# A change to a kernel

A Trainium2 kernel in raw Bass. Each change is traced through the code before it is run; then its result is given, and at the end why.

## The inputs

From the reference program:

~~~python
D_MODEL = 2048
BATCH = 1
SEQ = 256
DEPTH = 1
DEC_BATCH = 8
DEC_SEQ = 4
PAST_LEN = 1024
PAGE_SIZE = 128
GLA_HEADS = 4
GLA_DK = D_MODEL // 16
GLA_DV = D_MODEL // 8
GLA_GATE_RANK = 16
GLA_TAU = 16.0
GLA_CHUNK = 32
FOX_HEADS = 8
FOX_DH = D_MODEL // 16
Q_BLOCK = 128
N_GROUPS = 4
EXPERTS_PER_GROUP = 4
N_EXPERTS = N_GROUPS * EXPERTS_PER_GROUP
TOP_K_IN_GROUP = 2
D_EXPERT = D_MODEL // 4
RMS_EPS = 1e-6
GLA_KW = GLA_HEADS * GLA_DK
GLA_VW = GLA_HEADS * GLA_DV
FOX_W = FOX_HEADS * FOX_DH
IN_SPLIT = (GLA_KW, GLA_KW, GLA_VW, GLA_VW, GLA_GATE_RANK, FOX_W, FOX_W, FOX_W, FOX_HEADS, D_MODEL, D_MODEL)
D_IN = sum(IN_SPLIT)
kernel_name = 'hybrid_gla_fox_hmoe_step'
~~~

The reference program's inputs, by name, type and shape:

~~~text
x_prompt: float32 [1, 256, 2048]
x_sample: float32 [8, 4, 2048]
cache_k: float32 [1, 80, 128, 8, 128]
cache_v: float32 [1, 80, 128, 8, 128]
cache_logf: float32 [1, 80, 128, 8]
state_gla: float32 [1, 8, 4, 128, 256]
page_table: int32 [8, 8]
c_prompt: float32 [1, 2048]
c_sample: float32 [8, 2048]
w_ada: float32 [1, 2048, 12288]
b_ada: float32 [1, 12288]
g_norm1: float32 [1, 2048]
g_norm2: float32 [1, 2048]
g_final: float32 [2048]
w_in: float32 [1, 2048, 10264]
w_a2: float32 [1, 16, 512]
b_a: float32 [1, 512]
b_f: float32 [1, 8]
g_gla_norm: float32 [1, 256]
w_up_a: float32 [1, 1024, 2048]
w_up_b: float32 [1, 1024, 2048]
w_out: float32 [1, 2048, 2048]
w_grp: float32 [1, 2048, 4]
b_grp: float32 [1, 4]
w_exp: float32 [1, 2048, 16]
b_exp: float32 [1, 16]
w_gate_e: float32 [1, 16, 2048, 512]
w_up_e: float32 [1, 16, 2048, 512]
w_down_e: float32 [1, 16, 512, 2048]
~~~

## The kernel

This version passes the check below. Parts that the changes do not touch are left out, as marked.

~~~python
from contextlib import ExitStack
import concourse.bass as bass
from concourse import mybir
ALU = mybir.AluOpType
ACT = mybir.ActivationFunctionType
AX = mybir.AxisListType
F32 = mybir.dt.float32
I32 = mybir.dt.int32
P = 128
D = 2048
KT = D // P
TP = 256
DB, DT = 8, 4
TS = DB * DT
T = TP + TS
NC = 1 + DB
H_A, DV = 4, 256
VB = DV // P
H_B = 8
PAST, PAGE = 1024, 128
NPG = PAST // PAGE
# ... lines 22 to 24 left out
TT = 96
# ... lines 26 to 30 left out
SCALE = float(P) ** -0.5
BIG = 1e30
N_SMALL = 10
# ... lines 34 to 38 left out
COL_GA = COL_FB + 8
COL_GB = COL_GA + D
# ... lines 41 to 54 stand in the diff
        "table_ready list_ready").split(),
}
def ds(i, n):
    return bass.ds(i, n)
def build(nc, io, out):
    with ExitStack() as ctx:
        made = {}
        def sem(name):
            if name not in made:
                made[name] = ctx.enter_context(nc.semaphore(name))
            return made[name]
        reached = {name: 0 for name in STEPS}
        def step(name):
            for engine, names in STEPS.items():
                if name in names:
                    return sem(engine), names.index(name) + 1
        def reach(name):
            s, n = step(name)
            engine = [e for e, names in STEPS.items() if name in names][0]
            assert n == reached[engine] + 1, name
            reached[engine] = n
            return s
        def sb(name, shape, dt=F32):
# ... lines 78 to 82 left out
        work2 = sb("work2", [P, 2976])
        ident = sb("ident", [P, P])
        ones = sb("ones", [P, P])
        fox_mask = sb("fox_mask", [P, P])
        new_mask = sb("new_mask", [P, TS])
        own_seq = sb("own_seq", [P, DB])
# ... lines 89 to 93 left out
        ms = sb("ms", [P, T])
        brow = sb("brow", [1, 20])
        bfc = sb("bfc", [H_B, 1])
        ptab = sb("ptab", [1, DB * NPG], I32)
        fT = sb("fT", [H_B, T])
        shifted = sb("shifted", [P, TS])
        wtab = sb("wtab", [1, 2 + NWIN], I32)
# ... lines 101 to 106 stand in the diff
            return ring[:, (s % SLOTS) * SLOT:(s % SLOTS + 1) * SLOT]
        def ztile(i, n=1):
            return z[:, i * T:(i + n) * T].rearrange("p (n t) -> p n t", t=T)
        qa, ka, va, ra = ztile(0, 4), ztile(4, 4), ztile(8, 8), ztile(16, 8)
        qb, kb, vb = ztile(24, 8), ztile(32, 8), ztile(40, 8)
        oaT, obT, mgT = ztile(0, 8), qb, ztile(8, 16)
# ... lines 113 to 151 left out
        w3 = z[:, 8 * T:24 * T]
        kbTok = w3[:, 0:2048].rearrange("p (c n) -> p c n", c=2)
        prob = w3[:, 2048:2048 + 768].rearrange("p (c n) -> p c n", c=2)
        probT = w3[:, 2816:2816 + 768].rearrange("p (c n) -> p c n", c=2)
        lfTok = w3[:, 3600:3600 + 24].rearrange("p (c n) -> p c n", c=3)
        st_p = w3[:, 3640:3640 + 16]
        kbS = work2[0:TS, 0:1024]
# ... lines 159 to 175 stand in the diff
        x2tok = z[:, 3 * D:6 * D].rearrange("p (c n) -> p c n", c=3)
        iota_pos = z[:, 13312:13312 + T]
        before = z[0:TT, 13600:13600 + TT]
        blank = z[0:W, 13696:13696 + 4 * NWIN].rearrange("p (w n) -> p w n", n=4)
        rt = work2[0:TT, 1024:2300]
        rrow = work2[0:1, 2300:2300 + NE * NWIN].rearrange("p (w e) -> p w e", e=NE)
        wrt = work2[:, 2480:2480 + KT * 20].rearrange("p (k n) -> p k n", n=20)
        entry = work2[0:TT, 2800:2800 + NT * 8].rearrange("p (c s n) -> p c s n", c=NT, s=2)
        pos_i = work2[0:TT, 2840:2840 + 2 * NT].bitcast(I32)
# ... lines 185 to 220 left out
            return 16 * (place(n) + 1)
        def used(n, turn):
# ... lines 223 to 228 stand in the diff
            sp.dma_start(c_in[0:1, :], io["c_prompt"]).then_inc(sem("c_loaded"), 16)
            sp.dma_start(c_in[1:NC, :], io["c_sample"]).then_inc(sem("c_loaded"), 16)
            def load(dst, src):
                sp.dma_start(dst, src).then_inc(sem("small_loaded"), 16)
            load(bada_rows, io["b_ada"].rearrange("a (r n) -> (a r) n", n=P))
            for n, name in enumerate(("g_norm1", "g_norm2")):
                load(vec_rows[n * 16:(n + 1) * 16, :], io[name].rearrange("a (r n) -> (a r) n", n=P))
            load(vec_rows[32:48, :], io["g_final"].rearrange("(r n) -> r n", n=P))
# ... lines 237 to 242 left out
            sp.dma_start(x_in[:, 0:2, :], io["x_prompt"].rearrange("a (c p) n -> p (a c) n", p=P)).then_inc(sem("x_loaded"), 16)
            sp.dma_start(x_in[0:TS, 2, :], io["x_sample"].rearrange("b t n -> (b t) n")).then_inc(sem("x_loaded"), 16)
# ... lines 245 to 268 left out
            def pages(b, s):
                name = ("cache_k", "cache_v")[s // 2]
                for n in range(4):
                    pg = sp.value_load(ptab[0:1, ds(b * NPG + (s % 2 * 4 + n), 1)], min_val=0, max_val=io["cache_k"].shape[1] - 1)
# ... lines 273 to 325 left out
            for half in range(2):
                sp.dma_start(listed[half * W:(half + 1) * W, :], entries.rearrange("(p w) n -> p (w n)", p=W)).then_inc(sem("listed"), 16)
# ... lines 328 to 346 left out
        def _(pool):
# ... lines 348 to 351 left out
            pool.memset(own_seq[:, :], 1.0)
# ... lines 353 to 356 left out
            pool.affine_select(out=ident[:, :], in_=ident[:, :], compare_op=ALU.not_equal, fill=1.0,
                               base=0, pattern=[[-1, P]], channel_multiplier=1).then_inc(sem("ident_ready"), 1)
            pool.affine_select(out=fox_mask[:, :], in_=fox_mask[:, :], compare_op=ALU.is_ge, fill=-BIG, base=0,
# ... lines 360 to 370 stand in the diff
                                   pattern=[[-DT, DB]], channel_multiplier=1)
                pool.drain()
                pool.affine_select(out=o, in_=o, compare_op=ALU.is_ge, fill=0.0, base=DT - 1,
                                   pattern=[[DT, DB]], channel_multiplier=-1)
                pool.drain()
            pool.iota(ramp[:, :], pattern=[[-1, 4]], base=4, channel_multiplier=0, allow_small_or_imprecise_dtypes=True)
            pool.drain()
            pool.sem_inc(sem("consts_ready"), 1)
            pool.wait_ge(*step("vec_turned"))
            with pool.Fori(0, 2) as i:
# ... lines 381 to 386 stand in the diff
            for n, b in enumerate(LEVELS):
                v = level_mask[:, n, :].rearrange("p (m two t) -> p m two t", two=2, t=b)[:, :, 1, :]
                pool.memset(v, 1.0)
                pool.drain()
                pool.affine_select(out=v, in_=v, compare_op=ALU.is_ge, fill=0.0, base=0,
                                   pattern=[[-2 * b, P // (2 * b)], [0, b]], channel_multiplier=1)
                pool.drain()
                pool.affine_select(out=v, in_=v, compare_op=ALU.is_ge, fill=0.0, base=b - 1,
                                   pattern=[[2 * b, P // (2 * b)], [0, b]], channel_multiplier=-1)
# ... lines 396 to 405 left out
            pool.dma_start(out["v_prompt"][0, 0].rearrange("(c p) h d -> p c (h d)", p=P), vbTok).then_inc(sem("kv_stored"), 16)
            pool.dma_start(out["k_sample"][0].rearrange("b t h d -> (b t) (h d)"), kbS).then_inc(sem("kv_stored"), 16)
# ... lines 408 to 415 stand in the diff
                pool.drain()
                pool.tensor_scalar(oaT[:, n, :], oaT[:, n, :], vcol[:, V_GG + n % 2:V_GG + n % 2 + 1], None, ALU.mult)
            pool.drain()
# ... lines 419 to 431 stand in the diff
                               pattern=[[1, TT]], channel_multiplier=-1)
            for s in range(4):
                pool.iota(entry[:, :, :, s], pattern=[[TT if s == 0 else 2 * TT, NT], [0 if s == 0 else 2 * T, 2]], base=1 if s == 3 else 0,
                          channel_multiplier=1 if s == 0 else 2, allow_small_or_imprecise_dtypes=True)
            pool.memset(blank, 0.0)
            pool.drain()
            for s in (2, 3):
                pool.iota(blank[:, :, s], pattern=[[0, NWIN]], base=4 * T + (s - 2), channel_multiplier=2, allow_small_or_imprecise_dtypes=True)
# ... lines 440 to 473 left out
        def _(pe):
            def mm(o, lhsT, rhs, start, stop, free=False):
                return nc.tensor.matmul(o, lhsT, rhs, start=start, stop=stop, skip_group_check=free)
# ... lines 477 to 480 left out
            def tr(o, i):
                n = i.shape[0]
                return nc.tensor.transpose(o, i, ident[0:n, 0:n])
# ... lines 484 to 500 left out
            pe.wait_ge(sem("small_loaded"), 16 * N_SMALL)
# ... lines 502 to 526 left out
            pe.wait_ge(sem("h1_ready"), 1)
            pe.wait_ge(sem("mod_ready"), 2)
            def win_round(i, late_too):
# ... lines 530 to 560 left out
                if late_too:
                    pe.wait_ge(sem("mod_ready"), i + 2)
                    turn(i + 2, 2, 6)
            with pe.Fori(0, 2) as i:
                win_round(i, True)
# ... lines 566 to 571 stand in the diff
            last.then_inc(reach("lra_fb_ready"), 1)
            pe.wait_ge(*step("lra_copied"))
# ... lines 574 to 578 left out
            last.then_inc(reach("za_ready"), 1)
# ... lines 580 to 595 left out
            pe.wait_ge(sem("mod_ready"), 5)
# ... lines 597 to 599 left out
            pe.wait_ge(*step("za_read"))
            for n in range(8):
                last = tr(ps[0:TS, n // 4, (n % 4) * P:(n % 4 + 1) * P], va[:, n, TP:T])
            last.then_inc(reach("va_turned"), 1)
            pe.wait_ge(*step("va_copied"))
# ... lines 605 to 729 left out
            pe.wait_ge(sem("fox_out"), H_B)
            for g in range(2):
                for c in range(4):
# ... lines 733 to 780 stand in the diff
                score(b, 2)
                score(b, 3)
# ... lines 783 to 811 stand in the diff
                            else:
# ... lines 813 to 819 stand in the diff
                sample_sequence(b, True)
            sample_sequence(DB - 1, False)
            pe.wait_ge(sem("o_all_ready"), DB + 1)
            for g in range(2):
                last = tr(ps[:, 0, g * P:(g + 1) * P], o_all[:, g, :])
# ... lines 825 to 842 left out
            pe.wait_ge(sem("merged"), 17)
# ... lines 844 to 959 left out
        def _(act):
            def f(o, i, func, **kw):
                return nc.scalar.activation(o, i, func, **kw)
            act.wait_ge(sem("w_small_clear"), 1)
            act.dma_start(w_small[:, :, 0:16], io["w_in"][0, :, COL_LRA:COL_LRA + 16].rearrange("(k p) n -> p k n", p=P)).then_inc(sem("w_small_loaded"), 16)
            act.dma_start(w_small[:, :, 32:40], io["w_in"][0, :, COL_FB:COL_FB + 8].rearrange("(k p) n -> p k n", p=P)).then_inc(sem("w_small_loaded"), 16)
# ... lines 966 to 970 left out
            act.wait_ge(*step("ms1_ready"))
            f(ms[:, :], ms[:, :], ACT.Sqrt).then_inc(reach("root1_ready"), 1)
            for j in range(2):
                act.wait_ge(sem("mod_summed"), j + 1)
                f(mod_row[:, j, :], ps[:, j, :], ACT.Copy).then_inc(sem("mod_row_ready"), 1)
            for k in range(KT):
                act.wait_ge(sem("h1_scaled"), k + 1)
                f(hT[:, k, 0:TP], hT[:, k, 0:TP], ACT.Identity, bias=modT[:, k, 0:1]).then_inc(sem("h1_shifted"), 1)
            def win_round(i, late_too):
                for n in range(1, 12, 2):
                    act.wait_ge(sem("win_tile"), i * 12 + (n + 1))
                    f(z[:, ds(i * (12 * T) + n * T, T)], ps[:, n % 6, 0:T], ACT.Copy).then_inc(sem("win_bank_free1"), 1)
                    if n == 11 and late_too:
                        act.wait_ge(sem("mod_summed"), i + 3)
                        act.wait_ge(sem("mod_turned"), i + 2)
                        f(mod_row[:, 2, :], ps[:, 7, :], ACT.Copy).then_inc(sem("mod_row_ready"), 1)
            with act.Fori(0, 2) as i:
                win_round(i, True)
            with act.Fori(2, 4) as i:
                win_round(i, False)
            act.wait_ge(*step("lra_fb_ready"))
            act.dma_start(wa2, io["w_a2"][0]).then_inc(sem("wa2_loaded"), 16)
            act.wait_ge(sem("za_abs"), 1)
            f(buf[0], buf[0], ACT.Exp, scale=-1.0).then_inc(reach("za_exp"), 1)
# ... lines 995 to 1001 stand in the diff
                f(mod_row[:, 2, :], ps[:, 7, :], ACT.Copy).then_inc(sem("mod_row_ready"), 1)
            copy_mod_row(4)
            for n, b in enumerate(LEVELS):
                act.wait_ge(sem("level_rel"), n + 1)
                tt = T if b <= 2 else TP
                for m, half in ((0, 1), (1, 0)):
                    v = level_pair(n)[m][:, :, 0:tt].rearrange("p h (n two t) -> p h n two t", two=2, t=b)[:, :, :, half, :]
                    last = f(v, v, ACT.Exp)
                last.then_inc(sem("level_exp"), 1)
            act.wait_ge(*step("decay_rel"))
            f(buf[2], buf[2], ACT.Exp)
            f(buf[3], buf[3], ACT.Exp)
            f(decay, decay, ACT.Exp).then_inc(reach("decay_exp"), 1)
# ... lines 1015 to 1020 left out
            act.wait_ge(sem("state_updated"), DB)
            f(sig8, ra, ACT.Sigmoid).then_inc(reach("ra_sig"), 1)
            for h in range(H_B):
# ... lines 1024 to 1026 left out
                for q in range(2):
                    lo, n = q * P, P * (q + 1)
                    last = f(prob[:, h % 2, lo:lo + n], ps[:, 1 + h % 2, lo:lo + n], ACT.Exp,
# ... lines 1030 to 1056 stand in the diff
            with act.Fori(0, 4) as g:
                for n in (0, 1, 2, 3, 8, 9, 10, 11):
                    act.wait_ge(sem("up_tile"), g * 16 + (n + 1))
                    m = n if n < 4 else n - 4
                    if n == 0:
                        act.wait_ge(sem("merged"), g * 4 + 1)
                    f(sig_ab[:, m, :], ps[:, n % 8, 0:T], ACT.Sigmoid).then_inc(sem("gate_sig"), 1)
            act.wait_ge(sem("merged"), 17)
            act.dma_start(wrt[:, :, 0:4], io["w_grp"][0].rearrange("(k p) n -> p k n", p=P)).then_inc(sem("router_loaded"), 16)
            act.dma_start(wrt[:, :, 4:20], io["w_exp"][0].rearrange("(k p) n -> p k n", p=P)).then_inc(sem("router_loaded"), 16)
# ... lines 1067 to 1070 left out
            f(ms[:, :], ms[:, :], ACT.Sqrt).then_inc(reach("root2_ready"), 1)
            for k in range(KT):
                act.wait_ge(sem("h2_scaled"), k + 1)
                f(hT[:, k, 0:TP], hT[:, k, 0:TP], ACT.Identity, bias=modT[:, 48 + k, 0:1]).then_inc(sem("h2_shifted"), 1)
            for n in range(12):
                act.wait_ge(sem("htok_turned"), n + 1)
                f(hTok[:, n // 4, (n % 4) * 512:(n % 4 + 1) * 512], ps[0:TT, 2 + n % 4, :], ACT.Copy).then_inc(sem("htok_copied"), 1)
            act.wait_ge(sem("rt_shifted"), 1)
            f(rt[:, 400:412], rt[:, 400:412], ACT.Exp).then_inc(sem("rt_exp"), 1)
            act.wait_ge(sem("rt_shifted"), 2)
            f(rt[:, 420:423], rt[:, 420:423], ACT.Exp).then_inc(sem("rt_exp"), 1)
            for n in range(12):
                t = P if n < 8 else TS
                act.wait_ge(sem("x2_turned"), n + 1)
                f(x2tok[0:t, n // 4, (n % 4) * 512:(n % 4 + 1) * 512], ps[0:t, 2 + n % 4, :], ACT.Copy).then_inc(sem("x2_turned_copied"), 1)
            for n in range(8):
                act.wait_ge(sem("gate_turned"), n + 1)
                o, t = (gate_p, P) if n < 4 else (gate_s, TS)
                f(o[:, (n % 4) * 512:(n % 4 + 1) * 512], ps[0:t, 2 + n % 4, :], ACT.Copy).then_inc(sem("gate_copied"), 1)
# ... lines 1090 to 1097 left out
            with act.Fori(0, windows) as it:
                act.wait_ge(*used(MOE + 2, it))
                act.wait_ge(*used(MOE + 3, it))
                f(sg, ps[0:W, 0, :], ACT.Sigmoid).then_inc(sem("sg_ready"), 1)
                copy_rows(it + 2)
            for c in range(3):
                n = P if c < 2 else TS
                act.wait_ge(sem("x3_ready"), c + 1)
                f(y_b[0:n, c, :], y_a[0:n, c, :], ACT.Square, accum_out=tok_ss[0:n, c:c + 1]).then_inc(sem("x3_squared"), 1)
                act.wait_ge(sem("x3_squared"), c + 1)
                f(tok_rs[0:n, c:c + 1], tok_ss[0:n, c:c + 1], ACT.Sqrt, scale=1.0 / D, bias=eps_col[0:n]).then_inc(sem("x3_root"), 1)
        @block.vector
        def _(v):
            def tt(o, a, b, op):
                return nc.vector.tensor_tensor(o, a, b, op)
            def tsc(o, a, s1, s2, op0, op1=None):
                return nc.vector.tensor_scalar(o, a, s1, s2, op0) if op1 is None else nc.vector.tensor_scalar(o, a, s1, s2, op0, op1)
            def stt(o, a, s, b, op0, op1):
                return nc.vector.scalar_tensor_tensor(out=o, in0=a, scalar=s, in1=b, op0=op0, op1=op1)
            def copy(o, a):
# ... lines 1118 to 1124 stand in the diff
            v.wait_ge(*step("c_sig_ready"))
            tt(c_in[0:NC, :], c_in[0:NC, :], c_sig[0:NC, :], ALU.mult).then_inc(reach("c_silu"), 1)
            nc.vector.memset(cT, 0.0)
            v.drain()
            v.wait_ge(*step("c_turned"))
            copy(cT[:, :, 0:NC], ps[:, 5, 0:KT * NC].rearrange("p (k c) -> p k c", c=NC)).then_inc(reach("cT_ready"), 1)
# ... lines 1131 to 1133 left out
            v.wait_ge(*step("ss1_ready"))
            tsc(ms[:, :], ps[:, 4, 0:T], 1.0 / D, EPS, ALU.mult, ALU.add).then_inc(reach("ms1_ready"), 1)
            v.wait_ge(*step("root1_ready"))
            nc.vector.reciprocal(rstd[:, :], ms[:, :])
            v.wait_ge(*step("vec_turned"))
            copy(vcol[:, 0:150], ps[:, 6, 0:150])
            v.drain()
            def add_bias(section, bank):
# ... lines 1142 to 1146 left out
                bias = vcol[:, at].rearrange("p (c t) -> p t c", c=4).unsqueeze(3).to_broadcast([P, 4, 4, NC])
                tt(o, s, bias, ALU.add).then_inc(sem("mod_ready"), 1)
            for j in range(2):
                add_bias(j, 3 + j)
            v.wait_ge(sem("mod_ready"), 2)
            def modulate(tag, shift, scale, gain):
# ... lines 1153 to 1164 left out
                for k in range(KT):
                    stt(hT[:, k, 0:TP], xT[:, k, 0:TP], mod_a[:, k, 0:1], rstd[:, 0:TP], ALU.mult, ALU.mult).then_inc(sem(f"{tag}_scaled"), 1)
            modulate("h1", 0, KT, V_G1)
            def win_round(i, late_too):
                for n in range(0, 12, 2):
                    v.wait_ge(sem("win_tile"), i * 12 + (n + 1))
                    copy(z[:, ds(i * (12 * T) + n * T, T)], ps[:, n % 6, 0:T]).then_inc(sem("win_bank_free0"), 1)
                if late_too:
                    add_bias(i + 2, 6)
            with v.Fori(0, 2) as i:
# ... lines 1175 to 1180 stand in the diff
            copy(lraT, ps[0:16, 6, 0:T]).then_inc(reach("lra_copied"), 1)
            v.wait_ge(*step("za_ready"))
            for h in range(H_A):
                last = tsc(la[:, h, :], ps[:, h, 0:T], vcol[:, V_BA + h:V_BA + h + 1], None, ALU.add)
            last.then_inc(reach("za_read"), 1)
            v.drain()
            def log_sigmoid(x, e, a, b, c, tag, scale):
                tsc(e, x, -1.0, None, ALU.mult)
# ... lines 1189 to 1215 left out
            v.sem_inc(reach("logf_ready"), 1)
# ... lines 1217 to 1231 left out
            v.sem_inc(reach("va_copied"), 1)
# ... lines 1233 to 1295 left out
            v.sem_inc(reach("decay_rel"), 1)
# ... lines 1297 to 1308 left out
            v.sem_inc(reach("kt_copied"), 1)
# ... lines 1310 to 1389 left out
            for i in range(H_B + 1):
# ... lines 1391 to 1401 left out
                if 1 <= i <= H_B:
# ... lines 1403 to 1407 left out
                    for q in range(2):
                        lo, n = q * P, P * (q + 1)
                        tsc(prob[:, h % 2, lo:lo + n], prob[:, h % 2, lo:lo + n], den[:, q:q + 1], None, ALU.mult)
# ... lines 1411 to 1415 left out
                    copy(probT[:, h % 2, :], ps[:, 3, 0:3 * P]).then_inc(sem("fox_pt"), 1)
                    v.wait_ge(sem("fox_pv"), h + 1)
# ... lines 1418 to 1494 stand in the diff
            v.wait_ge(*step("o_all_turned"))
            copy(obT[:, :, TP:T].rearrange("p (g c) t -> p g c t", g=2), ps[:, 0, 0:2 * P].rearrange("p (g c t) -> p g c t", g=2, c=4))
# ... lines 1497 to 1499 left out
            with v.Fori(0, 4) as g:
                for half in range(2):
                    for t in range(4):
                        v.wait_ge(sem("gate_sig"), g * 8 + (4 * half + t + 1))
                        v.sem_inc(sem("up_bank_free"), 1)
                    for t in range(4):
# ... lines 1506 to 1510 left out
                        if half:
                            tt(mgT[:, ds(g * 4 + t, 1), :].rearrange("p a t -> p (a t)"), sig_ab[:, t, :], sig_ab[:, m, :], ALU.add)\
                                .then_inc(sem("merged"), 1)
# ... lines 1514 to 1526 left out
            tsc(ms[:, :], ps[:, 7, 0:T], 1.0 / D, EPS, ALU.mult, ALU.add).then_inc(reach("ms2_ready"), 1)
# ... lines 1528 to 1687 left out
def kernel(**inputs):
# ... lines 1689 to 1693 left out
    arrays, io, out = {}, {}, {}
    for name in _INS:
        a = _np.ascontiguousarray(inputs[name])
        arrays[f"in_{name}_dram"] = a
        io[name] = nc.dram_tensor(f"in_{name}_dram", a.shape, _mybir.dt.from_np(a.dtype), kind="ExternalInput").ap()
    for name, shape in _OUTS:
# ... lines 1700 to 1703 left out
~~~

## The check

Each version is built for the chip and then run in the instruction-level simulator with its race detector on. The run must end, and the outputs must be finite and agree with the reference within bounds. A version can fail by a data race, a semaphore race, a deadlock, NaN or inf, wrong values, a read of memory that it has not written, or a refusal by the build. The simulator fills memory that was never written with NaN and refuses most reads of bytes that still belong to an earlier tile. The race detector takes semaphore waits and drains, with what follows from them, as order. Queue order serves between TensorE's matmuls and transposes, except in the row-tile case below; on another engine it does not order a compute instruction's write after an earlier compute instruction's read, whatever the distance. It also counts as data races, when nothing orders them, two engines on one PSUM bank and 32-partition quadrant, reads included; two matmuls from different row tiles of one tiling mode into one bank and quadrant; and two Pool instructions in which different Q7 cores both read or both write the same 16 partitions, the cores being counted from each operand's start partition. A wait on an engine's compute instruction covers its earlier compute instructions. Most reads of SBUF or PSUM bytes last written under another tensor's name are refused, padding included.

## Change 1, to the kernel above

~~~diff
--- before.py
+++ after.py
@@ -41,14 +41,14 @@
 LEVELS = (64, 32, 16, 8, 4, 2, 1)
 STEPS = {
     "pe_step": (
-        "c_turned ss1_ready vec_turned lra_fb_ready za_ready va_turned kt_turned state1_ready "
+        "c_turned ss1_ready vec_turned past_summed lra_fb_ready za_ready va_turned kt_turned state1_ready "
         "oa_ready update2_ready os_own_ready os_state_ready os_turned ss_a_ready lf_turned "
         "s_new_ready o_all_turned ss2_ready logits_ready rank_ready").split(),
     "act_step": (
         "c_sig_ready root1_ready za_exp zf_exp q_scaled decay_exp oa_squared root_a_ready "
         "ra_sig root2_ready").split(),
     "dve_step": (
-        "c_silu cT_ready ms1_ready lra_copied za_read logf_ready va_copied decay_rel "
+        "c_silu cT_ready ms1_ready forgets_ready past_ready lra_copied za_read logf_ready va_copied decay_rel "
         "decayed_ready kt_copied state1_copied oa_copied gla_prompt_ready update2_used os_summed "
         "gla_sample_ready os_turned_copied gla_scratch_free ms_a_ready rs_a_ready rs_a_inverted "
         "kv_tok_ready f_ready s_new_copied ob_ready work_free ms2_ready member_ready pos_ready "
@@ -101,6 +101,7 @@
         eps_col = vcol[:, 150:151]
         h_rows = nc.dram_tensor("h_rows", [T, D], F32).ap()
         entries = nc.dram_tensor("entries", [W * NWIN, 4], F32).ap()
+        r_rows = nc.dram_tensor("r_rows", [DB * H_B * NPG, PAGE], F32).ap()
         y_rows = nc.dram_tensor("y_rows", [2 * NROW, D // 2], F32).ap()
         ps = ctx.enter_context(nc.psum_tensor("ps", [P, 8, 512], F32))
         def slot(s):
@@ -159,17 +160,18 @@
         vbS = work2[0:TS, 1024:2048]
         ktR = wk[:, 0:8 * 512].rearrange("p (n t) -> p n t", n=8)
         pS = wk[:, 4096:4096 + 2 * 1056].rearrange("p (g n) -> p g n", g=2)
+        r_rep = z[:, 32 * T:32 * T + 2 * PAST].rearrange("p (g n) -> p g n", g=2)
+        pE = z[:, 32 * T + 2 * PAST:32 * T + 2 * PAST + 2 * 1056].rearrange("p (g n) -> p g n", g=2)
         pTS = w3[:, 1280:3328].rearrange("p (g n t) -> p g n t", g=2, n=8)
         pTN = w3[0:TS, 3328:3584].rearrange("p (g t) -> p g t", g=2)
-        s_new = w3[:, 4200:4264].rearrange("p (g t) -> p g t", g=2)
         o_all = w3[:, 4300:4556].rearrange("p (g t) -> p g t", g=2)
-        fn_r = w3[:, 4560:4562]
         nfT = w3[0:H_B, 3700:3700 + T]
-        after = w3[:, 4000:4000 + P]
-        lf_in = w3[:, 0:64].rearrange("p (n h) -> p n h", h=H_B)
-        lf_a = w3[:, 64:128].rearrange("p (n h) -> p n h", h=H_B)
-        lf_b = w3[:, 128:192].rearrange("p (n h) -> p n h", h=H_B)
-        rT = w3[0:H_B, 256:256 + PAST]
+        lf_in = work2[:, 512:1024].rearrange("p (b n h) -> p b n h", b=DB, h=H_B)
+        lf_p = work2[:, 1024:1536].rearrange("p (b h n) -> p b h n", b=DB, h=H_B)
+        lf_b = work2[:, 512:1024].rearrange("p (b h n) -> p b h n", b=DB, h=H_B)
+        lf_p2, lf_b2 = (work2[:, o:o + 512].rearrange("p (a m) -> p a m", a=4) for o in (1024, 512))
+        r_all = work2[:, 512:1024].rearrange("p (a n) -> p a n", a=4)
+        after = ms[:, 0:P]
         st_s = w3[:, 200:232]
         sig_ab = work2[:, 0:8 * T].rearrange("p (n t) -> p n t", t=T)
         hTok = z[0:TT, 0:NT * D].rearrange("p (c n) -> p c n", c=NT)
@@ -223,6 +225,11 @@
             return sem(f"ring_free{n % SLOTS}"), turn + (freed(n) + 1)
         def later_place(m):
             return place(UP + m % 2) - LATER + m // 2
+        def key_bank(n):
+            return 5 if n == 15 else 4 + n % 3
+        def key_bank_copied(n):
+            before_n = [m for m in range(n - 16, n) if key_bank(m % 16) == key_bank(n)][-1]
+            return before_n % 2, 8 + before_n // 2 + 1
         block = ctx.enter_context(nc.Block())
         @block.sync
         def _(sp):
@@ -360,11 +367,11 @@
                                pattern=[[-1, P]], channel_multiplier=1)
             for h in range(4):
                 m = new_mask[32 * h:32 * h + 32, :]
-                pool.affine_select(out=m, in_=m, compare_op=ALU.is_ge, fill=-BIG, base=0,
+                pool.affine_select(out=m, in_=m, compare_op=ALU.is_ge, fill=BIG, base=0,
                                    pattern=[[-1, TS]], channel_multiplier=1)
                 pool.drain()
                 pool.affine_select(out=m.rearrange("p (b j) -> p b j", j=DT), in_=m.rearrange("p (b j) -> p b j", j=DT),
-                                   compare_op=ALU.is_ge, fill=-BIG, base=DT - 1,
+                                   compare_op=ALU.is_ge, fill=BIG, base=DT - 1,
                                    pattern=[[DT, DB], [0, DT]], channel_multiplier=-1)
                 o = own_seq[32 * h:32 * h + 32, :]
                 pool.affine_select(out=o, in_=o, compare_op=ALU.is_ge, fill=0.0, base=0,
@@ -381,6 +388,18 @@
                 for k in range(KT):
                     pool.wait_ge(sem(f"late_free{k % 2}"), i * 8 + (k // 2 + 1))
                     pool.dma_start(late[:, k % 2, :], io["w_ada"][0, k * P:(k + 1) * P, ds(i * D + 2 * D, D)]).then_inc(sem(f"late_full{k % 2}"), 16)
+            pool.wait_ge(sem("small_loaded"), 16 * N_SMALL)
+            pool.wait_ge(sem("mod_ready"), 2)
+            with pool.Fori(0, DB) as b:
+                for n in range(NPG):
+                    pg = pool.value_load(ptab[0:1, ds(b * NPG + n, 1)], min_val=0, max_val=io["cache_k"].shape[1] - 1)
+                    pool.dma_start(lf_in[:, ds(b, 1), n, :].rearrange("p a h -> p (a h)"),
+                                   io["cache_logf"][0, ds(pg, 1)].rearrange("a p h -> (a p) h")).then_inc(sem("lf_loaded"), 16)
+            pool.wait_ge(sem("h1_ready"), 1)
+            pool.affine_select(out=after, in_=ones[:, :], compare_op=ALU.is_gt, fill=0.0, base=0,
+                               pattern=[[-1, P]], channel_multiplier=1).then_inc(sem("after_ready"), 1)
+            pool.wait_ge(*step("past_ready"))
+            pool.dma_start(r_rows.rearrange("(a p) n -> p a n", p=P), r_all).then_inc(sem("r_stored"), 16)
             pool.wait_ge(*step("lra_fb_ready"))
             pool.memset(level_mask, 0.0)
             pool.drain()
@@ -408,8 +427,6 @@
             pool.dma_start(out["v_sample"][0].rearrange("b t h d -> (b t) (h d)"), vbS).then_inc(sem("kv_stored"), 16)
             pool.dma_start(out["logf_prompt"][0, 0].rearrange("(c p) h -> p c h", p=P), lfTok[:, 0:2, :]).then_inc(sem("kv_stored"), 16)
             pool.dma_start(out["logf_sample"][0].rearrange("b t h -> (b t) h"), lfTok[0:TS, 2, :]).then_inc(sem("kv_stored"), 16)
-            pool.affine_select(out=after, in_=ones[:, :], compare_op=ALU.is_gt, fill=0.0, base=0,
-                               pattern=[[-1, P]], channel_multiplier=1).then_inc(sem("after_ready"), 1)
             pool.wait_ge(*step("rs_a_inverted"))
             for n in range(8):
                 pool.tensor_tensor(oaT[:, n, :], oaT[:, n, :], rs4[:, n // 2, :], ALU.mult)
@@ -419,13 +436,15 @@
             pool.tensor_tensor(oaT, oaT, sig8, ALU.mult)
             pool.drain()
             pool.sem_inc(sem("oa_final"), 1)
-            pool.wait_ge(sem("small_loaded"), 16 * N_SMALL)
+            pool.wait_ge(sem("r_stored"), 16)
+            pool.wait_ge(*step("s_new_copied"))
+            r_heads = r_rows.rearrange("(m n) k -> m (n k)", n=NPG)
             with pool.Fori(0, DB) as b:
-                for n in range(NPG):
-                    pg = pool.value_load(ptab[0:1, ds(b * NPG + n, 1)], min_val=0, max_val=io["cache_k"].shape[1] - 1)
-                    if n == 0:
-                        pool.wait_ge(sem("lf_used"), b + 1)
-                    pool.dma_start(lf_in[:, n, :], io["cache_logf"][0, ds(pg, 1)].rearrange("a p h -> (a p) h")).then_inc(sem("lf_loaded"), 16)
+                for g in range(2):
+                    pool.wait_ge(sem("r_rep_free"), b * 2 + (g + 1))
+                    for c in range(4):
+                        pool.dma_start(r_rep[32 * c:32 * c + 32, g, :],
+                                       r_heads[ds(b * H_B + (4 * g + c), 1), :].to_broadcast([32, PAST])).then_inc(sem("r_rep_full"), 16)
             pool.wait_ge(*step("ob_ready"))
             pool.iota(iota_pos[:, :], pattern=[[1, T]], base=0, channel_multiplier=0, allow_small_or_imprecise_dtypes=True)
             pool.affine_select(out=before, in_=ones[0:TT, 0:TT], compare_op=ALU.is_gt, fill=0.0, base=0,
@@ -566,6 +585,12 @@
             with pe.Fori(2, 4) as i:
                 win_round(i, False)
             pe.wait_ge(sem("mod_ready"), 4)
+            pe.wait_ge(*step("forgets_ready"))
+            pe.wait_ge(sem("after_ready"), 1)
+            for a in range(4):
+                mm(ps[:, 7, a * P:(a + 1) * P], lf_p2[:, a, :], after[:, :], True, False)
+                last = mm(ps[:, 7, a * P:(a + 1) * P], lf_b2[:, a, :], ones[:, :], False, True)
+            last.then_inc(reach("past_summed"), 1)
             pe.wait_ge(sem("w_small_loaded"), 32)
             for k in range(KT):
                 last = mm(ps[0:40, 6, 0:T], w_small[:, k, :], hT[:, k, :], k == 0, k == KT - 1)
@@ -733,48 +758,33 @@
                     h = 4 * g + c
                     o = ps[32 * c:32 * c + 32, 0, g * TS:(g + 1) * TS]
                     mm(o, qb[:, h, TP:T], kb[:, h, TP:T], True, False)
-                    mm(o, ident[0:H_B, h:h + 1].to_broadcast([H_B, TS]), nfT[:, TP:T], False, False)
-                    mm(o, fT[:, TP:T], ident[0:H_B, h:h + 1].to_broadcast([H_B, TS]), False, True)
-                    last = mm(ps[32 * c:32 * c + 32, 1, g:g + 1], fT[:, TP:T], ident[0:H_B, h:h + 1], True, True)
+                    last = mm(o, ident[0:H_B, h:h + 1].to_broadcast([H_B, TS]), fT[:, TP:T], False, True)
             last.then_inc(reach("s_new_ready"), 1)
             pe.wait_ge(*step("s_new_copied"))
-            pe.wait_ge(sem("after_ready"), 1)
-            def past_forgets(b):
-                pe.wait_ge(sem("lf_summed"), b + 1)
-                for n in range(NPG):
-                    o = ps[0:H_B, 6 + n // 4, (n % 4) * PAGE:(n % 4 + 1) * PAGE]
-                    mm(o, lf_in[:, n, :], after[:, :], True, False)
-                    last = mm(o, lf_b[:, n, :], ones[:, :], False, True)
-                last.then_inc(sem("r_ready"), 1)
             def turn_keys(b, r):
                 g, half = r % 2, r // 2
                 if g == 0:
                     pe.wait_ge(sem(f"kv_full{half}"), b * 64 + 64)
                 for c in range(4):
                     n = 4 * r + c
-                    pe.wait_ge(sem("kt_copied%d" % (c % 2)), b * 8 + (n // 2 + 1))
+                    e, count = key_bank_copied(n)
+                    pe.wait_ge(sem(f"kt_copied{e}"), b * 8 + count)
                     w = slot(half)
                     for pgi in range(4):
-                        last = tr(ps[:, 4 + c % 2, pgi * PAGE:(pgi + 1) * PAGE],
+                        last = tr(ps[:, key_bank(n), pgi * PAGE:(pgi + 1) * PAGE],
                                   w[:, pgi * 1024 + (4 * g + c) * P:pgi * 1024 + (4 * g + c + 1) * P])
                     last.then_inc(sem("kt_turned_s"), 1)
                 if g == 1:
                     release("kt_turned_s", b * 16 + 4 * (r + 1), half)
             def score(b, r):
                 g, half = r % 2, r // 2
-                pe.wait_ge(sem("kt_copied0"), b * 8 + (2 * (r + 1) + 1))
-                pe.wait_ge(sem("kt_copied1"), b * 8 + (2 * (r + 1) + 1))
+                pe.wait_ge(sem("kt_copied0"), b * 8 + (8 + 2 * (r + 1)))
+                pe.wait_ge(sem("kt_copied1"), b * 8 + (8 + 2 * (r + 1)))
                 for c in range(4):
-                    mm(ps[32 * c:32 * c + 32, 2 * g + half, :], qb[:, 4 * g + c, TP:T], ktR[:, 4 * (r % 2) + c, :], True, False)
-                for c in range(4):
-                    h = 4 * g + c
-                    last = mm(ps[32 * c:32 * c + 32, 2 * g + half, :], ident[0:H_B, h:h + 1].to_broadcast([H_B, TS]),
-                              rT[:, half * 512:(half + 1) * 512], False, True)
+                    last = mm(ps[32 * c:32 * c + 32, 2 * g + half, :], qb[:, 4 * g + c, TP:T], ktR[:, 4 * (r % 2) + c, :], True, True)
                 last.then_inc(sem("s_scored"), 1)
             def sample_sequence(b, more):
-                pe.wait_ge(sem("r_copied"), b + 1)
                 score(b, 0)
-                pe.wait_ge(sem("o_all_ready"), b + 1)
                 turn_keys(b, 2)
                 score(b, 1)
                 turn_keys(b, 3)
@@ -783,29 +793,23 @@
                 if more:
                     turn_keys(b + 1, 0)
                     turn_keys(b + 1, 1)
+                pe.wait_ge(sem("o_all_ready"), b + 1)
                 for g in range(2):
                     pe.wait_ge(sem("s_prob"), b * 2 + (g + 1))
                     for q in range(2):
-                        if g:
-                            pe.wait_ge(sem("pt_copied"), b * 5 + (q + 1))
                         for n in range(4):
-                            last = tr(ps[:, 6 + q, n * P:(n + 1) * P], pS[:, g, (4 * q + n) * P:(4 * q + n + 1) * P])
+                            last = tr(ps[:, 2 * g + q, n * P:(n + 1) * P], pE[:, g, (4 * q + n) * P:(4 * q + n + 1) * P])
                         last.then_inc(sem("pt_turned"), 1)
-                pe.wait_ge(sem("pt_copied"), b * 5 + 3)
-                for g in range(2):
-                    last = tr(ps[0:TS, 6, g * P:(g + 1) * P], pS[:, g, PAST:PAST + TS])
-                last.then_inc(sem("pt_turned"), 1)
-                pe.wait_ge(sem("pt_copied"), b * 5 + 5)
-                if more:
-                    past_forgets(b + 1)
+                    tr(ps[0:TS, 7, (2 + g) * P:(3 + g) * P], pE[:, g, PAST:PAST + TS]).then_inc(sem("pt_turned"), 1)
                 for s in (2, 3):
                     pe.wait_ge(sem(f"kv_full{s}"), b * 64 + 64)
-                pe.wait_ge(sem("kt_copied1"), b * 8 + (13 if more else 9))
                 for g in range(2):
+                    pe.wait_ge(sem("pt_copied0"), b * 4 + 2 * (g + 1))
+                    pe.wait_ge(sem("pt_copied1"), b * 2 + (g + 1))
                     for n in range(NPG + 1):
                         for c in range(4):
                             h = 4 * g + c
-                            o = ps[32 * c:32 * c + 32, 5, g * P:(g + 1) * P]
+                            o = ps[32 * c:32 * c + 32, 7, g * P:(g + 1) * P]
                             if n < NPG:
                                 v = slot(2 + n // 4)[:, (n % 4) * 1024 + h * P:(n % 4) * 1024 + (h + 1) * P]
                                 last = mm(o, pTS[:, g, n, 32 * c:32 * c + 32], v, n == 0, False)
@@ -813,7 +817,6 @@
                                 last = mm(o, pTN[:, g, 32 * c:32 * c + 32], vbS[:, h * P:(h + 1) * P], False, True)
                 last.then_inc(sem("o_b_ready"), 1)
                 release("o_b_ready", b + 1, 2, 3)
-            past_forgets(0)
             turn_keys(0, 0)
             turn_keys(0, 1)
             with pe.Fori(0, DB - 1) as b:
@@ -995,7 +998,8 @@
             act.wait_ge(sem("zf_abs"), 1)
             f(ms[0:H_B, :], ms[0:H_B, :], ACT.Exp, scale=-1.0).then_inc(reach("zf_exp"), 1)
             f(qa, qa, ACT.Copy, scale=SCALE)
-            f(qb, qb, ACT.Copy, scale=SCALE).then_inc(reach("q_scaled"), 1)
+            f(qb[:, :, 0:TP], qb[:, :, 0:TP], ACT.Copy, scale=SCALE)
+            f(qb[:, :, TP:T], qb[:, :, TP:T], ACT.Copy, scale=-SCALE).then_inc(reach("q_scaled"), 1)
             def copy_mod_row(sec):
                 act.wait_ge(sem("mod_summed"), sec + 1)
                 act.wait_ge(sem("mod_turned"), sec)
@@ -1030,27 +1034,29 @@
                              bias=st_p[:, 4 * (h % 2) + q:4 * (h % 2) + q + 1],
                              accum_out=st_p[:, 8 + 4 * (h % 2) + q:8 + 4 * (h % 2) + q + 1])
                 last.then_inc(sem("fox_exp"), 1)
-            def copy_keys(b, r, used):
-                for n in range(4 * r + 1, 4 * r + 4, 2):
+            def copy_keys(b, used, *batches):
+                for n in batches:
                     act.wait_ge(sem("kt_turned_s"), b * 16 + (n + 1))
                     if used is not None:
                         act.wait_ge(sem("s_scored"), used)
-                    f(ktR[:, 4 * (r % 2) + n % 4, :], ps[:, 5, :], ACT.Copy).then_inc(sem("kt_copied1"), 1)
+                    f(ktR[:, 4 * (n // 4 % 2) + n % 4, :], ps[:, key_bank(n), :], ACT.Copy).then_inc(sem("kt_copied1"), 1)
             def sample_sequence(b, more):
-                for r in (2, 3):
-                    copy_keys(b, r, b * 4 + (r - 1))
+                copy_keys(b, b * 4 + 1, 9, 11)
+                copy_keys(b, b * 4 + 2, 13, 15)
                 for g in range(2):
                     act.wait_ge(sem("s_max"), b * 2 + (g + 1))
-                    f(pS[:, g, 0:PAST].rearrange("p (a n) -> p a n", a=2), ps[:, 2 * g:2 * g + 2, :], ACT.Exp,
-                      bias=st_s[:, 4 * g:4 * g + 1], accum_out=st_s[:, 4 * g + 1:4 * g + 2])
-                    f(pS[:, g, PAST:PAST + TS], s_new[:, g, :], ACT.Exp,
-                      bias=st_s[:, 4 * g + 3:4 * g + 4], accum_out=st_s[:, 4 * g + 2:4 * g + 3]).then_inc(sem("s_prob"), 1)
+                    f(pE[:, g, :], pS[:, g, :], ACT.Exp, scale=-1.0, bias=st_s[:, 4 * g:4 * g + 1],
+                      accum_out=st_s[:, 24 + g:25 + g]).then_inc(sem("s_prob"), 1)
+                    if more and g == 0:
+                        copy_keys(b + 1, b * 4 + 3, 1)
                 if more:
-                    for r in (0, 1):
-                        copy_keys(b + 1, r, b * 4 + (3 + r))
+                    copy_keys(b + 1, b * 4 + 3, 3)
+                    copy_keys(b + 1, b * 4 + 4, 5, 7)
+                for g in range(2):
+                    act.wait_ge(sem("pt_turned"), b * 6 + (3 * g + 2))
+                    f(pTS[:, g, 4:8, :], ps[:, 2 * g + 1, :].rearrange("p (n t) -> p n t", n=4), ACT.Copy).then_inc(sem("pt_copied1"), 1)
             act.wait_ge(sem("oa_final"), 1)
-            for r in (0, 1):
-                copy_keys(0, r, None)
+            copy_keys(0, None, 1, 3, 5, 7)
             with act.Fori(0, DB - 1) as b:
                 sample_sequence(b, True)
             sample_sequence(DB - 1, False)
@@ -1118,7 +1124,7 @@
                 return nc.vector.tensor_copy(o, a)
             for name, n in (("late_free0", 1), ("late_free1", 1), ("win_bank_free0", 3), ("win_bank_free1", 3),
                             ("up_bank_free", 8), ("gate_up_read", 1),
-                            ("merged", 1), ("o_all_ready", 1), ("kt_copied0", 1), ("kt_copied1", 1),
+                            ("merged", 1), ("o_all_ready", 1), ("kt_copied0", 8), ("kt_copied1", 8), ("r_rep_free", 2),
                             *((f"ring_free{s}", 1) for s in range(SLOTS)),
                             ("y_bank_free", 1), ("y_out_free", 1)):
                 v.sem_inc(sem(name), n)
@@ -1175,6 +1181,17 @@
                 win_round(i, True)
             with v.Fori(2, 4) as i:
                 win_round(i, False)
+            v.wait_ge(sem("lf_loaded"), 16 * DB * NPG)
+            copy(lf_p, lf_in.rearrange("p b n h -> p b h n"))
+            v.drain()
+            nc.vector.memset(lf_b[:, :, :, NPG - 1], 0.0)
+            v.drain()
+            for n in range(NPG - 2, -1, -1):
+                tt(lf_b[:, :, :, n], lf_b[:, :, :, n + 1], lf_p[:, :, :, n + 1], ALU.add)
+                v.drain()
+            v.sem_inc(reach("forgets_ready"), 1)
+            v.wait_ge(*step("past_summed"))
+            tsc(r_all, ps[:, 7, :].rearrange("p (a n) -> p a n", a=4), -1.0, None, ALU.mult).then_inc(reach("past_ready"), 1)
             v.wait_ge(*step("lra_fb_ready"))
             v.wait_ge(sem("small_loaded"), 16 * N_SMALL)
             tsc(fT[:, :], ps[32:40, 6, 0:T], bfc[:, 0:1], None, ALU.add)
@@ -1418,77 +1435,50 @@
                     copy(obT[:, h, 0:TP], ps[:, 4 + h % 2, 0:TP]).then_inc(sem("fox_out"), 1)
             v.wait_ge(sem("kv_stored"), 6 * 16)
             v.wait_ge(sem("oa_final"), 1)
-            v.sem_inc(sem("lf_used"), 1)
             v.wait_ge(*step("s_new_ready"))
-            tt(s_new, ps[:, 0, 0:2 * TS].rearrange("p (g t) -> p g t", g=2), new_mask[:, :].unsqueeze(1).to_broadcast([P, 2, TS]), ALU.add)
-            copy(fn_r, ps[:, 1, 0:2])
+            tt(pS[:, :, PAST:PAST + TS], ps[:, 0, 0:2 * TS].rearrange("p (g t) -> p g t", g=2),
+               new_mask[:, :].unsqueeze(1).to_broadcast([P, 2, TS]), ALU.add)
             nc.vector.memset(o_all, 0.0)
             v.drain()
+            nc.vector.tensor_reduce(st_s[:, 16:18], pS[:, :, PAST:PAST + TS], AX.X, ALU.min)
+            v.drain()
             v.sem_inc(reach("s_new_copied"), 1)
-            def sum_forgets(b):
-                v.wait_ge(sem("lf_loaded"), b * (16 * NPG) + 16 * NPG)
-                nc.vector.memset(lf_b[:, NPG - 1:NPG, :], 0.0)
-                v.drain()
-                for n in range(NPG - 2, -1, -1):
-                    tt(lf_b[:, n, :], lf_b[:, n + 1, :], lf_in[:, n + 1, :], ALU.add)
-                    v.drain()
-                v.sem_inc(sem("lf_summed"), 1)
-            def copy_forgets(b):
-                v.wait_ge(sem("r_ready"), b + 1)
-                copy(rT.rearrange("p (a n) -> p a n", a=2), ps[0:H_B, 6:8, :]).then_inc(sem("r_copied"), 1)
-                v.sem_inc(sem("lf_used"), 1)
-            def copy_keys(b, r, used):
-                for n in range(4 * r, 4 * r + 4, 2):
+            def copy_keys(b, used, *batches):
+                for n in batches:
                     v.wait_ge(sem("kt_turned_s"), b * 16 + (n + 1))
                     if used is not None:
                         v.wait_ge(sem("s_scored"), used)
-                    copy(ktR[:, 4 * (r % 2) + n % 4, :], ps[:, 4, :]).then_inc(sem("kt_copied0"), 1)
+                    copy(ktR[:, 4 * (n // 4 % 2) + n % 4, :], ps[:, key_bank(n), :]).then_inc(sem("kt_copied0"), 1)
             def sample_sequence(b, more):
-                for r in (2, 3):
-                    copy_keys(b, r, b * 4 + (r - 1))
+                copy_keys(b, b * 4 + 1, 8, 10)
+                copy_keys(b, b * 4 + 2, 12, 14)
                 for g in range(2):
-                    m = st_s[:, 4 * g:4 * g + 1]
                     v.wait_ge(sem("s_scored"), b * 4 + (3 + g))
-                    nc.vector.tensor_reduce(st_s[:, 16 + 4 * g:17 + 4 * g], ps[:, 2 * g:2 * g + 2, :], AX.XY, ALU.max)
-                    nc.vector.tensor_reduce(st_s[:, 17 + 4 * g:18 + 4 * g], s_new[:, g, :], AX.X, ALU.max)
-                    v.drain()
-                    tt(st_s[:, 16 + 4 * g:17 + 4 * g], st_s[:, 16 + 4 * g:17 + 4 * g], fn_r[:, g:g + 1], ALU.add)
-                    v.drain()
-                    tt(st_s[:, 18 + 4 * g:19 + 4 * g], st_s[:, 16 + 4 * g:17 + 4 * g], st_s[:, 17 + 4 * g:18 + 4 * g], ALU.max)
-                    v.drain()
-                    tsc(st_s[:, 4 * g + 3:4 * g + 4], st_s[:, 18 + 4 * g:19 + 4 * g], -1.0, None, ALU.mult)
-                    tt(m, fn_r[:, g:g + 1], st_s[:, 18 + 4 * g:19 + 4 * g], ALU.subtract)
+                    v.wait_ge(sem("r_rep_full"), b * 128 + 64 * (g + 1))
+                    nc.vector.tensor_tensor_reduce(pS[:, g, 0:PAST].rearrange("p (a n) -> p a n", a=2), ps[:, 2 * g:2 * g + 2, :],
+                                                   r_rep[:, g, :].rearrange("p (a n) -> p a n", a=2), 1.0, st_s[:, 16 + g:17 + g],
+                                                   ALU.add, ALU.min, st_s[:, 4 * g:4 * g + 1])
                     v.drain()
                     v.sem_inc(sem("s_max"), 1)
+                    v.sem_inc(sem("r_rep_free"), 1)
                 if more:
-                    for r in (0, 1):
-                        copy_keys(b + 1, r, b * 4 + (3 + r))
-                    sum_forgets(b + 1)
-                for n in range(5):
-                    v.wait_ge(sem("pt_turned"), b * 5 + (n + 1))
-                    if n < 4:
-                        last = copy(pTS[:, n // 2, 4 * (n % 2):4 * (n % 2) + 4, :], ps[:, 6 + n % 2, :].rearrange("p (n t) -> p n t", n=4))
-                    else:
-                        last = copy(pTN, ps[0:TS, 6, 0:2 * P].rearrange("p (g t) -> p g t", g=2))
-                    last.then_inc(sem("pt_copied"), 1)
-                if more:
-                    copy_forgets(b + 1)
+                    copy_keys(b + 1, b * 4 + 3, 0, 2)
+                    copy_keys(b + 1, b * 4 + 4, 4, 6)
                 for g in range(2):
-                    tt(st_s[:, 24 + g:25 + g], st_s[:, 4 * g + 1:4 * g + 2], st_s[:, 4 * g + 2:4 * g + 3], ALU.add)
-                v.drain()
-                nc.vector.reciprocal(st_s[:, 24:26], st_s[:, 24:26])
-                v.drain()
-                tsc(st_s[:, 26:28], st_s[:, 24:26], own_seq[:, ds(b, 1)], None, ALU.mult)
+                    v.wait_ge(sem("pt_turned"), b * 6 + (3 * g + 1))
+                    copy(pTS[:, g, 0:4, :], ps[:, 2 * g, :].rearrange("p (n t) -> p n t", n=4)).then_inc(sem("pt_copied0"), 1)
+                    v.wait_ge(sem("pt_turned"), b * 6 + (3 * g + 3))
+                    copy(pTN[:, g, :], ps[0:TS, 7, (2 + g) * P:(3 + g) * P]).then_inc(sem("pt_copied0"), 1)
+                nc.vector.reciprocal(st_s[:, 26:28], st_s[:, 24:26])
+                v.drain()
+                tsc(st_s[:, 26:28], st_s[:, 26:28], own_seq[:, ds(b, 1)], None, ALU.mult)
                 v.drain()
                 v.wait_ge(sem("o_b_ready"), b + 1)
                 for g in range(2):
-                    last = stt(o_all[:, g, :], ps[:, 5, g * P:(g + 1) * P], st_s[:, 26 + g:27 + g], o_all[:, g, :], ALU.mult, ALU.add)
+                    last = stt(o_all[:, g, :], ps[:, 7, g * P:(g + 1) * P], st_s[:, 26 + g:27 + g], o_all[:, g, :], ALU.mult, ALU.add)
                 v.drain()
                 v.sem_inc(sem("o_all_ready"), 1)
-            sum_forgets(0)
-            copy_forgets(0)
-            for r in (0, 1):
-                copy_keys(0, r, None)
+            copy_keys(0, None, 0, 2, 4, 6)
             with v.Fori(0, DB - 1) as b:
                 sample_sequence(b, True)
             sample_sequence(DB - 1, False)
~~~

### Trace

1. Hunks in order.
- STEPS gains `past_summed` (PE) and `forgets_ready past_ready` (DVE).
- A new DRAM tensor `r_rows` [512, 128] appears.
- Views: `r_rep` and `pE` in `z`; `lf_in`, `lf_p`, `lf_b`, `r_all` in `work2`; `after` in `ms[:, 0:P]`. `s_new`, `fn_r` and `rT` go.
- `key_bank` rotates key transposes over banks 4, 5, 6.
- Pool: mask fill becomes `BIG`. All 64 logf loads, `after` and the `r_rows` store move early. A late loop fills `r_rep`.
- PE: bank 7 past sums, a two-term `s_new`, new waits, transposes in banks 0 to 3 and 7, output in bank 7.
- ACT: sample `qb` is scaled by `-SCALE`, keys are copied, exp goes into `pE`, and it copies half of `pTS`.
- DVE: seeds of 8 and 2, early forget sums, a fused add/min, `pt_copied0`.

2. Step order. DVE order is ms1_ready, forgets_ready, past_ready, lra_copied, which matches the list. PE has past_summed between vec_turned and lra_fb_ready. The assertion in `reach` holds.

3. Early sums. `lf_p` is (b h n). The loop runs n=6 down to 0, so `lf_b[n]` sums the pages after n. `after[p,j]` is 1 for p>j. For a=0 the output row m is b*64+h*8+n with b in {0,1}. `r_all` is its negative, and the row a*128+p of `r_rows` fits. Each a has start=True, then its accumulating partner directly after. A later start clears bits in bank 7 but not data, so finished groups survive.

4. Does `memset(lf_b...)` destroy `lf_in` too early? Both are `work2[:, 512:1024]`. DVE waits for 16*64=1024 on `lf_loaded`, copies to `lf_p` and drains first. DVE overwrites the same bytes as `r_all` only after `past_summed`, when PE has finished reading `lf_b2`.

5. `ms` as `after`: Pool writes after `h1_ready`. PE reads before `past_summed`, and DVE waits on that before the later `ms[0:H_B]` work, which ACT follows through `zf_abs`. The producer of `h1_ready` is left out. The earlier occupants of `work2` before `mod_ready` 2 are left out too.

6. Who frees `r_all` after the store? Pool issues
`pool.dma_start(r_rows..., r_all).then_inc(sem("r_stored"), 16)`.
This DMA reads `work2[:, 512:1024]` on all 128 partitions. `r_stored` is a new name, so every wait on it must be in the diff. The only one is `pool.wait_ge(sem("r_stored"), 16)`, placed after `pool.sem_inc(sem("oa_final"), 1)`.
Meanwhile `kbS = work2[0:TS, 0:1024]` covers partitions 0 to 31, columns 512 to 1023 of the same bytes. Pool's program has `pool.dma_start(out["k_sample"]..., kbS)` before the rs4 multiplies, hence before the r_stored wait. The `kbS` contents were therefore produced by another engine earlier than that wait. The writing line is left out, but the write must precede its store.

7. Is some other event covering the DMA's read? Through a later Pool increment with no Pool drain before it PE, DVE and ACT could know of Pool's issue, but issue is not completion. The Trainium skill's DMA page says completion is not FIFO per issuing engine, and that the ordering a kernel author has is the completion semaphore. `past_ready` precedes the DMA and orders nothing after it. A later Pool DMA whose semaphore is awaited would not establish that this one has completed either. The `kbS` write is thus unordered after the DMA's read: a data race on SBUF.

8. `r_rows` itself: its readers come after the `r_stored` wait on the same engine, so write and read in DRAM are ordered.

9. `r_rep` spans z columns 9216 to 11264 and `pE` 11264 to 13376, the old `kb`/`vb` range of 9216 to 13824. Pool waits for `s_new_copied`, which follows `s_new_ready`, the last `kb` read. ACT's `pE` write follows `s_max`. `iota_pos` at 13312 overlaps the end of `pE`, but it is written after `ob_ready`.

10. `r_rep_full`, b=0: the seed of `r_rep_free` is 2, so Pool passes the waits for 1 and 2 at once and issues eight DMAs, four for each g, total 128. DVE for g=0 waits `b * 128 + 64 * (g + 1)` = 64. DMAs of g=1 also raise that semaphore. With one g=0 engine share still outstanding, partial increments from g=1 can make 64. The skill's DMA page describes exactly this for two DMAs in flight on one semaphore. For b=3, g=0 the wait is 448 while g=1's 64 can be arriving as soon as its slot is free. This is a second fault, a wait that different increments can meet, found later in the run.

11. Key banks: n=0 uses 4 and its predecessor is m=-4, giving (0, 7), met by the seed of 8. n=3 uses 4 after m=0, count 9. n=15 uses 5 after m=13, giving (1, 15). n=1 of the next sequence follows m=-1, giving (1, 8). `score(b,0)` waits for b*8+10 on both, which is two copies each. `ktR` reuse for n=8 waits s_scored b*4+1, and for b+1 n=0 waits b*4+3. These counts agree.

12. Probability banks: transposes for g=0 go to banks 0 and 1 after `s_prob` 1, when DVE has read both. Those for g=1 go to 2 and 3 after `s_prob` 2. `pt_turned` makes 6 per sequence and the waits at 3g+1, 3g+2, 3g+3 fit. `pt_copied0` gives 4 and `pt_copied1` gives 2. PE and DVE on bank 7: the `pTN` transpose of g=1 could meet DVE's `pTN` copy of g=0. PE issues g=1's `tr(ps[0:TS, 7, ...])` after `s_prob` b*2+2 only, with no wait on `pt_copied0`. DVE can be reading bank 7, partitions 0 to 31, after `pt_turned` b*6+3. Nothing orders this pair, so it is a second data race, on a PSUM bank. Likewise PE's g=0 output matmuls into bank 7 wait only `pt_copied0` b*4+2, while DVE may be copying g=1's `pTN` from bank 7.

13. Arithmetic: pS holds -(qk) - r, and for new keys -(qk) + f_k with +BIG where masked. exp(-pS + min) matches the softmax, with the query's f cancelled. The reduction is seeded by the minimum over new keys. One input is PSUM and the other SBUF, which is legal. The argument order of the fused reduce is not shown.

14. Weighing: the values would probably come out right, and no cycle of waits appears. Unordered accesses stand in three places: `r_all` against `kbS`, bank 7 between PE and DVE on the first sequence, and the shared `r_rep_full` count. The first two are data races on memory; the semaphore race is met around the first fused reduce, after the `kbS` write and before bank 7. A data race is forecast first.

Verdict before the run: it fails with a data race (chance of passing: 8 in 100).

### Result

The version failed with a semaphore race.

~~~text
SemaphoreRace: DVE (I-6233) waits for semaphore $153 r_rep_full >= 64, which can be met by Pool (I-1461) (incremented it to 16), Pool (I-1468) (incremented it to 32), Pool (I-1475) (incremented it to 48), Pool (I-1482) (incremented it to 64) and also by Pool (I-1492) (incremented it to 80), Pool (I-1499) (incremented it to 96), Pool (I-1506) (incremented it to 112), Pool (I-1513) (incremented it to 128): on hardware the wait may pass after either.
~~~

## Trying a fix

Step 10 found it: at b=0, g=0, DVE wants 64 of `r_rep_full`, while Pool's I-1492 to I-1513 belong to g=1. Each g needs its own count. Steps 12 and 6 name further unordered accesses, on bank 7 and (likely, through `kbS`) on `r_all`; waits order both.

~~~diff
--- before.py
+++ after.py
@@ -445,5 +445,5 @@
                     for c in range(4):
                         pool.dma_start(r_rep[32 * c:32 * c + 32, g, :],
-                                       r_heads[ds(b * H_B + (4 * g + c), 1), :].to_broadcast([32, PAST])).then_inc(sem("r_rep_full"), 16)
+                                       r_heads[ds(b * H_B + (4 * g + c), 1), :].to_broadcast([32, PAST])).then_inc(sem(f"r_rep_full{g}"), 16)
             pool.wait_ge(*step("ob_ready"))
             pool.iota(iota_pos[:, :], pattern=[[1, T]], base=0, channel_multiplier=0, allow_small_or_imprecise_dtypes=True)
@@ -801,9 +801,11 @@
                             last = tr(ps[:, 2 * g + q, n * P:(n + 1) * P], pE[:, g, (4 * q + n) * P:(4 * q + n + 1) * P])
                         last.then_inc(sem("pt_turned"), 1)
+                    if g:
+                        pe.wait_ge(sem("pt_copied0"), b * 4 + 2)
                     tr(ps[0:TS, 7, (2 + g) * P:(3 + g) * P], pE[:, g, PAST:PAST + TS]).then_inc(sem("pt_turned"), 1)
                 for s in (2, 3):
                     pe.wait_ge(sem(f"kv_full{s}"), b * 64 + 64)
                 for g in range(2):
-                    pe.wait_ge(sem("pt_copied0"), b * 4 + 2 * (g + 1))
+                    pe.wait_ge(sem("pt_copied0"), b * 4 + 4)
                     pe.wait_ge(sem("pt_copied1"), b * 2 + (g + 1))
                     for n in range(NPG + 1):
@@ -1193,4 +1195,5 @@
             v.wait_ge(*step("past_summed"))
             tsc(r_all, ps[:, 7, :].rearrange("p (a n) -> p a n", a=4), -1.0, None, ALU.mult).then_inc(reach("past_ready"), 1)
+            v.wait_ge(sem("r_stored"), 16)
             v.wait_ge(*step("lra_fb_ready"))
             v.wait_ge(sem("small_loaded"), 16 * N_SMALL)
@@ -1455,5 +1458,5 @@
                 for g in range(2):
                     v.wait_ge(sem("s_scored"), b * 4 + (3 + g))
-                    v.wait_ge(sem("r_rep_full"), b * 128 + 64 * (g + 1))
+                    v.wait_ge(sem(f"r_rep_full{g}"), b * 64 + 64)
                     nc.vector.tensor_tensor_reduce(pS[:, g, 0:PAST].rearrange("p (a n) -> p a n", a=2), ps[:, 2 * g:2 * g + 2, :],
                                                    r_rep[:, g, :].rearrange("p (a n) -> p a n", a=2), 1.0, st_s[:, 16 + g:17 + g],
~~~

Each g now counts 64 per sequence; the next sequence's fills follow `r_rep_free`, raised after DVE's wait. PE enters bank 7 for g=1 only after DVE copied g=0, and starts the outputs after both copies. Those copies need only key batches already turned and `pt_turned` counts already given, so no cycle appears. Writers in left-out lines and the untested fused reduce remain the risks; passing is more likely than not. Chance of passing: 77 in 100.

The patched version passed the check.

The run confirms that the patched version passes; it was not run on a chip. Splitting `r_rep_full` cures the fault. The bank 7 waits give up the overlap of the g = 0 output matmuls with DVE's g = 1 `pTN` copy. The `r_stored` wait rests on a guess at the left-out writer of `kbS` and may be more order than needed. No hunk was tested alone.

## Why change 1 failed

The rule comes from the Trainium skill's DMA page: DMAs in flight on one semaphore can fill each other's count. A chip could therefore let the fused reduce read `r_rep[:, 0, :]` before it is complete, which is harm (not run). An increment that a wait does not count is safe when ordered after the wait or after the counted ones; the g = 1 increments are neither. Before the change, the `lf_loaded` wait took in all eight loads of a sequence, and the next loads waited for `lf_used`.

The trace in hindsight. Step 10 derived this fault correctly, down to 64 and the g = 1 increments. The ranking in step 14, built on steps 6 and 7, was wrong: it put `r_all` against `kbS` first. The instruction that writes `kbS` is not printed, yet step 7 called the pair unordered and made it a basis of the verdict. The patched version puts an `r_stored` wait on DVE, so its pass does not show whether the pair was ordered before. The failing run does: the `kbS` write comes before the fused reduce, and no race on the pair was reported ahead of the semaphore race; the pair's state on a chip is not settled. Step 7 also erred in dismissing later Pool DMAs: the hazard is the DMA's read of `r_all`, and within one ring a later packet's write comes after an earlier packet's read, so a wait for a later Pool DMA's full count can order that read wherever the two share their rings.

Step 12's bank 7 conflict holds by the code (not run alone). PE's g = 1 `pE` transpose had no wait for DVE's g = 0 `pTN` copy from bank 7, and PE's g = 0 output matmuls, which wait for that copy, had no wait for the g = 1 copy. The patched version orders both pairs through `pt_copied0`.

Step 14 itself placed the fused reduce before bank 7. Without the unprinted writer, the printed order of waits already pointed to the semaphore race.

To carry over. When a prefetch loop issues DMAs for two buffer halves, check whether the free-count seed lets both halves be in flight on one completion semaphore; a wait is then unsafe if an increment that it does not count can be in flight beside the counted ones. Even the joint total is not enough where an early free count lets in a refill: here the b = 1, g = 0 fills may start before DVE waits for 128. Do not rank a race above it when one of its two accesses is not printed.
